# A change to a kernel

A Trainium2 kernel in raw Bass. Each change is traced through the code before it is run; then its result is given, and at the end why.

## The inputs

From the reference program:

~~~python
D_MODEL = 1024
BATCH = 1
SEQ = 256
DEPTH = 1
DEC_BATCH = 8
DEC_SEQ = 1
PAST_LEN = 1024
PAGE_SIZE = 128
N_HEADS_A = 8
HEAD_DIM_A = 64
MOBA_BLOCK = 256
MOBA_TOPK = 3
N_HEADS_B = 4
HEAD_DIM_B = 64
V_DIM_B = 2 * HEAD_DIM_B
WIDTH_A = N_HEADS_A * HEAD_DIM_A
WIDTH_B = N_HEADS_B * 2 * HEAD_DIM_B
D_IN = 3 * WIDTH_A + 3 * WIDTH_B + 2 * D_MODEL
D_FF = 2816
N_MOD = 9
Q_BLOCK = 128
RMS_EPS = 1e-6
kernel_name = "hybrid_moba_diffattn_macaron_step"
~~~

The reference program's inputs, by name, type and shape:

~~~text
x_prompt: float32 [1, 256, 1024]
x_sample: float32 [8, 1, 1024]
cache_k_moba: float32 [1, 80, 128, 8, 64]
cache_v_moba: float32 [1, 80, 128, 8, 64]
cache_k_diff: float32 [1, 80, 128, 4, 128]
cache_v_diff: float32 [1, 80, 128, 4, 128]
page_table: int32 [8, 8]
c_prompt: float32 [1, 1024]
c_sample: float32 [8, 1024]
w_ada: float32 [1, 1024, 9216]
b_ada: float32 [1, 9216]
norm_ffn1: float32 [1, 1024]
ffn1_w_gate: float32 [1, 1024, 2816]
ffn1_w_up: float32 [1, 1024, 2816]
ffn1_w_down: float32 [1, 2816, 1024]
norm_mix: float32 [1, 1024]
w_in: float32 [1, 1024, 5120]
qn_moba: float32 [1, 64]
kn_moba: float32 [1, 64]
qn_diff: float32 [1, 64]
kn_diff: float32 [1, 64]
lambda_q1: float32 [1, 64]
lambda_k1: float32 [1, 64]
lambda_q2: float32 [1, 64]
lambda_k2: float32 [1, 64]
subln_diff: float32 [1, 128]
w_branch_moba: float32 [1, 512, 1024]
w_branch_diff: float32 [1, 512, 1024]
w_out: float32 [1, 1024, 1024]
norm_ffn2: float32 [1, 1024]
ffn2_w_gate: float32 [1, 1024, 2816]
ffn2_w_up: float32 [1, 1024, 2816]
ffn2_w_down: float32 [1, 2816, 1024]
~~~

## The kernel

This version passes the check below. Parts that the changes do not touch are left out, as marked.

~~~python
from contextlib import ExitStack
import numpy as np
import concourse.bass as bass
from concourse import mybir
F32 = mybir.dt.float32
F32R = mybir.dt.float32r
I32 = mybir.dt.int32
ALU = mybir.AluOpType
ACT = mybir.ActivationFunctionType
AX = mybir.AxisListType
P = 128
D = 1024
KC = D // P
TP = 256
TS = 8
T = TP + TS
FF = 2816
FC = FF // P
NPAIR = FC // 2
NMOD = 9
PAST = 1024
PAGE = 128
NPG = PAST // PAGE
NPHYS = 80
EPS = 1e-6
LAM_INIT = 0.2
UNIT = 2048
SLOTS = 4
ADAC = NMOD * D // 512
KVS = 3
BIG = 1e30
W_FF1, W_DN1 = 0, 22
W_QKV, W_GATE, W_BR, W_OUT = 34, 46, 54, 58
W_FF2, W_DN2 = 62, 84
ADA_PRO = 4
def stream_plan():
    plan = []
    ada = lambda c: [("ada", c, 0), ("ada", c, 1)]
    for c in range(ADA_PRO):
        plan += ada(c)
    for i in range(NPAIR):
        plan += [("w", W_FF1 + 2 * i)] + ada(ADA_PRO + i) + [("w", W_FF1 + 2 * i + 1)]
    for i in range(3):
        plan += [("w", W_DN1 + 4 * i + u) for u in range(4)] + ada(ADA_PRO + NPAIR + i)
    plan += [("w", n) for n in range(W_QKV, W_DN2 + 12)]
    return plan
PLAN = stream_plan()
def slots():
    where, fills, before = {}, {}, {}
    last = [None] * SLOTS
    age, count = list(range(-SLOTS, 0)), [0] * SLOTS
    for i, key in enumerate(PLAN):
        lent = key[0] == "w" and W_GATE <= key[1] < W_OUT
        s = min(range(SLOTS - 1 if lent else SLOTS), key=lambda j: age[j])
        age[s] = i
        count[s] += 1
        where[key], fills[key], before[key] = s, count[s], last[s]
        last[s] = key
    return where, fills, before
WHERE, FILLS, BEFORE = slots()
LENT = SLOTS - 1
LENT_LAST = max(n for kind, n, *_ in PLAN if kind == "w" and n < W_GATE and WHERE[(kind, n)] == LENT)
def slot_of(key):
    return WHERE[key]
def landed(key):
    return 16 * FILLS[key]
CW = {}
def _columns():
    at = 0
    for name, w in (("ident", 128), ("blockdiag", 128), ("ones", 128), ("half", 2), ("sel9", 9), ("sel8", 8), ("perm", 128), ("sel4", 4),
                    ("negslope", 1), ("pageslope", 8), ("coef1", 1), ("coeflam", 1), ("rowA", 1), ("tri", 16),
                    ("dist", 384), ("distrow", 128), ("maskA", 512), ("maskB", 512)):
        CW[name] = (at, w)
        at += w
    return at
NCONST = _columns()
def slope_of_row(j):
    return 2.0 ** -(j + 1) if j < 8 else 2.0 ** (-2.0 * ((j - 8) // 2 + 1))
def constants():
    c = np.zeros((P, NCONST), np.float32)
    def put(name, a):
        c[:, CW[name][0]:CW[name][0] + CW[name][1]] = a
# ... lines 83 to 111 left out
class Chain:
    def __init__(self, eng, sem):
        self.eng, self.sem, self.base, self.n = eng, sem, 0, 0
    def link(self, ins):
        ins.then_inc(self.sem, 1)
        self.n += 1
        self.eng.wait_ge(self.sem, self.base + self.n)
    def enter(self, i, first, per):
        self.base, self.n, self.per = self.n + (i - first) * per, 0, per
        self.at = self.base
    def leave(self, before, count):
        assert self.n == self.per
        self.base, self.n = 0, before + count * self.per
def build(nc, A, O):
    ctx = ExitStack()
    with ctx:
        at = [((nc.sbuf_base + 31) // 32) * 32]
        end = nc.sbuf_usable_end
        def place(name, shape, dt=F32, where=None):
            size = int(np.prod(shape[1:])) * 4
            where = where if where is not None else at
            h = nc.alloc_sbuf_tensor_at(name, shape, dt, offset=where[0])
            where[0] = (where[0] + size + 31) // 32 * 32
            assert where[0] <= end, (name, where[0], end)
            return h
        def sem(name):
            return ctx.enter_context(nc.semaphore(name))
        const = place("const", [P, NCONST])
        raw_at = [at[0] + 4 * UNIT * s for s in range(SLOTS)]
        raw = [place(f"raw{s}", [P, UNIT]) for s in range(SLOTS)]
        whi = [place(f"whi{s}", [P, UNIT], F32R) for s in range(2)]
        wlo = [place(f"wlo{s}", [P, UNIT], F32R) for s in range(2)]
        x = place("x", [P, KC, T])
        hhi = place("hhi", [P, KC, T], F32R)
        hlo_at = at[0]
        hlo = place("hlo", [P, KC, T], F32R)
        mod = place("mod", [P, NMOD * KC, 9])
        par = place("par", [P, NROWS])
        adarow = place("adarow", [P, 512])
        csilu = place("csilu", [P, KC, 32])
        work_at = at[0]
        work = place("work", [P, KC, T])
        rstd = place("rstd", [P, 2, T])
        misc = place("misc", [P, 64])
        tmps = place("tmps", [P, 2, TS])
        region = at[0]
        r = [region]
        ahi = place("ahi", [P, FC, T], F32R, r)
        alo = place("alo", [P, FC, T], F32R, r)
# ... lines 161 to 172 left out
        qT = place("qT", [P, KC, T], where=r)
        kT = place("kT", [P, KC, T], where=r)
        vtok = place("vtok", [P, 2, D], where=r)
        vtoks = place("vtoks", [TS, D], where=r)
        gT = place("gT", [P, 2 * KC, T], where=r)
        stat = place("stat", [P, 64], where=r)
        sall_at = r[0]
        probT = place("probT", [P, NPG, P], where=r)
        area = r[0]
        qpad = [place(f"qpad{s}", [P, KC, 64], where=[sall_at + s * KC * 64 * 4]) for s in range(2)]
        r = [area]
        vT = [place(f"vT{p}", [P, 2, T], where=r) for p in range(2)]
        kst = place("kst", [P, 2, 256], where=r)
        ksts = place("ksts", [TS, 256], where=r)
        sqb = place("sqb", [P, 2, T], where=r)
        r = [area]
        kTs = [[place(f"kTs{a}{s}", [P, 512], where=r) for s in range(2)] for a in "AB"]
        r = [area]
        prob = place("prob", [P, PAST], where=r)
        b0 = place("b0", [P, P], where=r)
        ecur = place("ecur", [P, P], where=r)
        dcur = place("dcur", [TS, P], where=r)
        plog = [place(f"plog{h}", [P, 384], where=r) for h in range(2)]
        pts_at = r[0]
        r = [area]
        om = place("om", [P, 2, 512], where=r)
        r = [pts_at]
        pts = [place(f"pts{h}", [P, 384], where=r) for h in range(2)]
        ncur = place("ncur", [P, 1], where=r)
        ev0 = place("ev0", [P, P], where=r)
        r = [area]
        osq = place("osq", [P, 4, T], where=r)
        r = [hlo_at]
        wpad = [place(f"wpad{s}", [P, NPG, 2, 56], where=r) for s in range(2)]
        bank = ctx.enter_context(nc.psum_tensor("bank", [P, 8, 512], F32))
        def C(name, lo=0, hi=None):
            a, w = CW[name]
            return const[:, a + lo:a + (w if hi is None else hi)]
        ident = C("ident")
        s_raw = [sem(f"raw_landed{s}") for s in range(SLOTS)]
        s_rows, s_crow, s_x, s_const = sem("rows_landed"), sem("crow_landed"), sem("x_landed"), sem("const_landed")
        s_const_late = sem("late_const_landed")
        s_hi, s_lo, s_gemm = sem("hi_ready"), sem("lo_ready"), sem("gemm_done")
        s_ada, s_adarow, s_sel, s_mod = sem("ada_multiplied"), sem("adarow_ready"), sem("ada_turned"), sem("mod_ready")
        s_zero = sem("csilu_zeroed")
        s_parT, s_par, s_csilu = sem("params_turned"), sem("params_ready"), sem("csilu_ready")
        s_xT, s_xfirst = sem("x_turned"), sem("x_first")
# ... lines 220 to 232 left out
        s_sig, s_sigend = sem("gate_out"), sem("last_gates_ready")
# ... lines 234 to 239 left out
        s_ppT, s_pps, s_po, s_pout = sem("prompt_probs_turned"), sem("prompt_probs_ready"), sem("prompt_out"), sem("prompt_out_ready")
        s_samp, s_wzero, s_wpad = sem("sample_out_ready"), sem("weights_zeroed"), sem("weights_padded")
        s_osq, s_osum, s_ovar, s_orstd, s_o = sem("o_squares"), sem("o_summed"), sem("o_variance"), sem("o_rstd"), sem("o_ready")
        s_mix = sem("mix_ready")
        s_yT, s_ys, s_yout = sem("y_turned"), sem("y_staged"), sem("y_stored")
        s_vch, s_ach = sem("vector_steps"), sem("scalar_steps")
# ... lines 246 to 249 left out
        def km(w):
            return w[0].rearrange("(k p) n -> p k n", p=P)
        def ff_block(w, i):
            return km(w)[:, :, bass.ds(i * 256, 256)]
# ... lines 254 to 268 left out
        def half_view(tensor, key, t):
            n = key[1]
            nk, w = (KC, 256) if W_FF1 <= n < W_DN1 or W_FF2 <= n < W_DN2 else fixed_block(n)[1:]
            return tensor[:, 0:nk * w].rearrange("p (k n) -> p k n", k=nk)[:, :, t * w // 2:(t + 1) * w // 2]
        def half_done(n, t):
            return 2 * n + t + 1
        CACHE_K = (A["cache_k_moba"][0].rearrange("n t h d -> n t (h d)"), A["cache_k_diff"][0].rearrange("n t h d -> n t (h d)"))
        CACHE_V = (A["cache_v_moba"][0].rearrange("n t h d -> n t (h d)"), A["cache_v_diff"][0].rearrange("n t h d -> n t (h d)"))
        def kv_slot(ab, use):
            if use % KVS < KVS - 1:
                return kv[ab][use % KVS]
            return kv_lent[ab]
        def load_half(eng, ab, cache, s, half, use):
            for q in range(4):
                g = 4 * half + q
                page = eng.value_load(A["page_table"][s:s + 1, g:g + 1], min_val=0, max_val=NPHYS - 1)
                eng.dma_start(kv_slot(ab, use)[:, q, :], cache[bass.ds(page, 1)].rearrange("a t d -> (a t) d")).then_inc(s_kv[ab][use % KVS], 16)
        def kv_landed(use):
            return 64 * (use // KVS + 1)
# ... lines 288 to 300 left out
        def chunk_of(ab, g):
            return (g + 2 * ab) % 4
        def turned_chunk(eng, ab, s, g, copy):
            eng.wait_ge(s_kTp[ab], NPG * s + g + 1)
            if NPG * s + g >= 2:
                eng.wait_ge(s_kS[ab], NPG * s + g - 1)
            copy(kTs[ab][g % 2][:, :], bank[:, 2 + 2 * (g % 2) + ab, :]).then_inc(s_kTs[ab], 1)
        def gate(eng, s, func):
            eng.wait_ge(s_gemm, half_done(W_GATE + s, 1))
            b = 2 if s == 7 else 0
            nc.scalar.activation(gT[:, 2 * s:2 * s + 2, :], bank[:, b:b + 2, 0:T], func).then_inc(s_sig, 1)
        @block.sync
        def _(sp):
            def slot_free(key, shift=0):
                prev = BEFORE[key]
                if prev is None:
                    return
                if slot_of(key) == LENT and key[0] == "w" and prev[0] == "w" and prev[1] < W_GATE <= key[1]:
                    sp.wait_ge(s_pv, 2 * (4 * TS - 1 - (4 * TS - 1 - (KVS - 1)) % KVS - 16) + 1)
                if prev[0] == "ada":
                    sp.wait_ge(s_ada, prev[1] + 1 + shift)
                else:
                    sp.wait_ge(s_lo, half_done(prev[1], 1) + 2 * shift)
            def load_ada(c, half, key, shift=0):
                slot_free(key, shift)
                src = A["w_ada"][0].rearrange("(k p) n -> p k n", p=P)[:, 4 * half:4 * half + 4, bass.ds(c * 512, 512)]
                s = slot_of(key)
                sp.dma_start(raw[s][:, :].rearrange("p (k n) -> p k n", k=4), src).then_inc(s_raw[s], 16)
            def load_w(n):
                src, nk, w = fixed_block(n)
                slot_free(("w", n))
                s = slot_of(("w", n))
                sp.dma_start(raw[s][:, 0:nk * w].rearrange("p (k n) -> p k n", k=nk), src).then_inc(s_raw[s], 16)
            def load_ff(w, i, key, shift=0):
                slot_free(key, shift)
                s = slot_of(key)
                sp.dma_start(raw[s][:, :].rearrange("p (k n) -> p k n", k=KC), ff_block(w, i)).then_inc(s_raw[s], 16)
# ... lines 338 to 340 left out
            def ff1_step(i, first, rate):
                d = i - first if rate else 0
                load_ff(gate_w[0], i, ("w", W_FF1 + 2 * first), 2 * d)
                load_ada(ADA_PRO + i, 0, ("ada", ADA_PRO + first, 0), d)
                load_ada(ADA_PRO + i, 1, ("ada", ADA_PRO + first, 1), d)
                load_ff(up_w[0], i, ("w", W_FF1 + 2 * first + 1), 2 * d)
# ... lines 347 to 375 left out
            def ff2_pair(i, key_pair, d):
                load_ff(gate_w[1], i, ("w", W_FF2 + 2 * key_pair), 2 * d)
                load_ff(up_w[1], i, ("w", W_FF2 + 2 * key_pair + 1), 2 * d)
# ... lines 379 to 394 left out
        def _(pool):
# ... lines 396 to 403 left out
            for u in range(12):
# ... lines 405 to 415 left out
                srcs = ksts[:, :] if kind == 1 else vtoks[:, f0:f0 + 256]
                pool.dma_start(dst, src).then_inc(s_rowout, 16)
                pool.dma_start(dsts, srcs).then_inc(s_rowout, 16)
            for use in range(KVS - 1, 4 * TS):
                kv_load(pool, 1, use)
        @block.scalar
        def _(a):
# ... lines 423 to 426 left out
            def hi(n, t, key=None, d=0):
                key = key or ("w", n)
                s = slot_of(key)
                a.wait_ge(s_raw[s], landed(key) + 16 * d)
                if not (isinstance(n, int) and n < 2):
                    recut = isinstance(n, int) and n in (W_BR, W_BR + 1, W_OUT, W_OUT + 1)
                    a.wait_ge(s_gemm, half_done(n, 1 if recut else t) - 4)
                nc.scalar.activation(half_view(whi[key[1] % 2], key, t), half_view(raw[s], key, t), ACT.Copy).then_inc(s_hi, 1)
            def ada_row(c):
                a.wait_ge(s_ada, c + 1)
                if not (isinstance(c, int) and c == 0):
                    a.wait_ge(s_sel, c)
                nc.scalar.activation(adarow[:, :], bank[:, 4, :], ACT.Copy).then_inc(s_adarow, 1)
            def squares(cb, ready, count):
                a.wait_ge(ready, count)
                nc.scalar.activation(work[:, 2 * cb:2 * cb + 2, :], x[:, 2 * cb:2 * cb + 2, :], ACT.Square).then_inc(s_sq, 1)
            def root(ap, ready, count, done):
                a.wait_ge(ready, count)
                nc.scalar.activation(ap, ap, ACT.Sqrt).then_inc(done, 1)
            def norm_hi(t):
                sh = 3 * t * KC
                for c in range(KC):
                    a.wait_ge(s_h, KC * t + c + 1)
                    nc.scalar.activation(hhi[:, c, 0:TP], work[:, c, 0:TP], ACT.Identity, bias=mod[:, sh + c, 0:1]).then_inc(s_hhi, 1)
            def silu(i, base, pairs):
                a.wait_ge(s_gemm, half_done(base + 2 * i, 1))
                if not (isinstance(i, int) and i + pairs == 0):
                    a.wait_ge(s_act, pairs + i)
                nc.scalar.activation(sil[:, :, :], bank[:, 0:2, 0:T], ACT.Silu).then_inc(s_sil, 1)
            def act_hi(i, pairs):
                a.wait_ge(s_act, pairs + i + 1)
                nc.scalar.activation(ahi[:, bass.ds(2 * i, 2), :], act[:, :, :], ACT.Copy).then_inc(s_ahi, 1)
            def ff_turn(i, base, pairs, key_i, d, ada):
                k = lambda u: ("w", base + 2 * key_i + u)
# ... lines 461 to 491 left out
            def y_out(cb):
                a.wait_ge(s_yT, cb + 1)
                nc.scalar.activation(yst[:, :, cb * 256:cb * 256 + 256], bank[:, 4, :].rearrange("p (a n) -> p a n", a=2), ACT.Copy).then_inc(s_ys, 1)
                nc.scalar.activation(ysts[:, cb * 256:cb * 256 + 256], bank[0:TS, 5, 0:256], ACT.Copy).then_inc(s_ys, 1)
            def down(first, ada):
                for m in range(3, 27 if ada else 24):
                    if ada and m in (12, 20):
                        ada_row(ADA_PRO + NPAIR + (m - 12) // 8)
                    if not ada and m in (14, 20):
                        y_out((m - 14) // 6)
                    if ada and m in (11, 17, 23):
                        squares((m - 11) // 6, s_xup, (m - 11) // 6 + 1)
                    hi(first + m // 2, m % 2)
# ... lines 505 to 509 left out
            def tokens(w, tk):
                ab, kind, p = w // 6, w % 6 // 2, w % 2
                a.wait_ge(s_turn, tk)
                f0 = 512 * ab + 256 * p
                if kind == 1 and tk > 1:
                    a.wait_ge(s_rowout, 32 * (tk - 1))
                dst = kst[:, :, :] if kind == 1 else vtok[:, :, f0:f0 + 256]
                dsts = ksts[:, :] if kind == 1 else vtoks[:, f0:f0 + 256]
                nc.scalar.activation(dst, bank[:, 4, :].rearrange("p (a n) -> p a n", a=2), ACT.Copy).then_inc(s_tok, 1)
                nc.scalar.activation(dsts, bank[0:TS, 5, 0:256], ACT.Copy).then_inc(s_tok, 1)
            nsq = tk = 0
            for u in range(14):
# ... lines 522 to 537 left out
                if kind < 2:
                    dst = (qT, kT)[kind]
                    nc.scalar.activation(dst[:, c0:c0 + 2, :], src, ACT.Copy)
                    if nsq:
                        a.wait_ge(s_nsum, nsq)
                    nc.scalar.activation(sqb[:, :, :], src, ACT.Square).then_inc(s_proj, 1)
                    nsq += 1
                else:
                    nc.scalar.activation(vT[p][:, :, :], src, ACT.Copy).then_inc(s_proj, 1)
            for s in range(TS):
                if s == 0:
# ... lines 549 to 563 left out
            def prompt_exp(c):
                for h in range(2):
                    a.wait_ge(s_plog, 2 * c + h + 1)
                    o = 16 * h + 16
                    nc.scalar.activation(plog[h][:, 0:128], plog[h][:, 0:128], ACT.Exp, bias=stat[:, o + 3:o + 4], accum_out=stat[:, o + 5:o + 6])
                    nc.scalar.activation(plog[h][:, 128:384], plog[h][:, 128:384], ACT.Exp, bias=stat[:, o + 4:o + 5],
                                         accum_out=stat[:, o + 6:o + 7]).then_inc(s_pexp, 1)
            a.wait_ge(s_pT, 1)
            nc.scalar.activation(probT[:, :, :], bank[:, 6:8, :].rearrange("p a (g r) -> p (a g) r", g=4), ACT.Copy).then_inc(s_pTs, 1)
            a.wait_ge(s_pTs, 1)
            a.wait_ge(s_wzero, 1)
            def pad_weights(c):
                if c >= 2:
                    a.wait_ge(s_pv, 4 * (c - 1))
                nc.scalar.activation(wpad[c % 2][:, :, :, 24:32], probT[:, :, :].rearrange("p g (a r) -> p g a r", a=2)[:, :, :, 8 * c:8 * c + 8],
                                     ACT.Copy).then_inc(s_wpad, 1)
            pad_weights(0)
            pad_weights(1)
            a.wait_ge(s_dps, 1)
            nc.scalar.activation(dcur[:, :], bank[0:TS, 3, 0:P], ACT.Copy).then_inc(s_dcur, 1)
            npp = 0
            prompt_exp(0)
            for c in range(KC):
                for h in range(2 if c < 4 else 1):
                    npp += 1
                    a.wait_ge(s_ppT, npp)
                    if c:
                        a.wait_ge(s_po, c)
                    nc.scalar.activation(pts[h][:, :], bank[:, 6 + h, 0:384], ACT.Copy).then_inc(s_pps, 1)
                if c + 1 < KC:
                    prompt_exp(c + 1)
                a.wait_ge(s_po, c + 1)
                nc.scalar.activation(qT[:, c, 0:TP], bank[:, 2, 0:TP], ACT.Copy).then_inc(s_pout, 1)
                if c + 2 < KC:
                    pad_weights(c + 2)
                if 1 <= c <= 2:
                    hi(W_BR + c - 1, 0)
                    hi(W_BR + c - 1, 1)
            a.wait_ge(s_samp, 1)
            a.wait_ge(s_pout, KC)
            nc.scalar.activation(osq[:, :, :], qT[:, 4:8, :], ACT.Square).then_inc(s_osq, 1)
            nc.scalar.activation(hhi[:, 0:4, :], qT[:, 0:4, :], ACT.Copy).then_inc(s_ohi, 1)
            nc.scalar.activation(gT[:, 12:16, :], gT[:, 12:16, :], ACT.Sigmoid).then_inc(s_sigend, 1)
            root(osq[:, :, :], s_ovar, 1, s_orstd)
            a.wait_ge(s_o, 1)
            nc.scalar.activation(hhi[:, 4:8, :], qT[:, 4:8, :], ACT.Copy).then_inc(s_ohi, 1)
            for m in range(4, 10):
                hi(W_BR + m // 2, m % 2)
            a.wait_ge(s_mix, 1)
            nc.scalar.activation(ahi[:, 0:4, :], gT[:, 0:4, :], ACT.Copy).then_inc(s_ahi, 1)
            hi(W_OUT + 1, 0)
            hi(W_OUT + 1, 1)
            a.wait_ge(s_mix, 2)
            nc.scalar.activation(ahi[:, 4:8, :], gT[:, 4:8, :], ACT.Copy).then_inc(s_ahi, 1)
            for m in range(4, 11):
                if m in (6, 8, 10):
                    squares((m - 6) // 2, s_xup, 5 + (m - 6) // 2)
                hi(W_OUT + m // 2, m % 2)
            squares(3, s_xup, 8)
            root(rstd[:, 0, :], s_var, 3, s_rstd)
            nc.scalar.activation(misc[:, 20:21], misc[:, 21:22], ACT.Silu)
            norm_hi(2)
            with a.Fori(0, NPAIR // 2) as i:
                ff_turn(2 * i, W_FF2, NPAIR, 0, i, False)
# ... lines 628 to 633 left out
        def _(v):
            ch = Chain(v, s_vch)
            dve = nc.vector
            def lo(n, t, key=None, d=0):
                key = key or ("w", n)
                s = slot_of(key)
                v.wait_ge(s_raw[s], landed(key) + 16 * d)
                v.wait_ge(s_hi, half_done(n, t))
                dve.tensor_tensor(half_view(wlo[key[1] % 2], key, t), half_view(raw[s], key, t), half_view(whi[key[1] % 2], key, t).bitcast(F32),
                                  ALU.subtract).then_inc(s_lo, 1)
            def mod_add(c):
                v.wait_ge(s_sel, c + 1)
                b = par[:, bass.ds(R_BADA + 4 * c, 4)].unsqueeze(2).broadcast_to([P, 4, 9])
                dve.tensor_tensor(mod[:, bass.ds(4 * c, 4), :], bank[:, 5, 0:36].rearrange("p (t m) -> p t m", t=4), b, ALU.add).then_inc(s_mod, 1)
            def coefficients(t, row):
                m0 = (3 * t + 1) * KC
                gain = par[:, row:row + KC].unsqueeze(2).broadcast_to([P, KC, 9])
                ch.link(dve.scalar_tensor_tensor(out=mod[:, m0:m0 + KC, :], in0=mod[:, m0:m0 + KC, :], scalar=1.0, in1=gain, op0=ALU.add, op1=ALU.mult))
            def variance(t):
                v.wait_ge(s_ssum, t + 1)
                ch.link(dve.tensor_scalar(rstd[:, 0, :], bank[:, 6, 0:T], 1.0 / D, EPS, ALU.mult, ALU.add))
                dve.reciprocal(rstd[:, 0, :], rstd[:, 0, :]).then_inc(s_var, 1)
            def norm_rows(t):
                v.wait_ge(s_rstd, t + 1)
# ... lines 658 to 664 left out
                def scaled(c):
                    dve.scalar_tensor_tensor(out=work[:, c, 0:TP], in0=x[:, c, 0:TP], scalar=mod[:, sc + c, 0:1], in1=rstd[:, 0, 0:TP],
                                             op0=ALU.mult, op1=ALU.mult).then_inc(s_h, 1)
                scaled(0)
                for c in range(KC):
# ... lines 670 to 673 left out
                    dve.scalar_tensor_tensor(out=hlo[:, c, 0:TP], in0=work[:, c, 0:TP], scalar=mod[:, sh + c, 0:1], in1=hhi[:, c, 0:TP].bitcast(F32),
                                             op0=ALU.add, op1=ALU.subtract).then_inc(s_hlo, 1)
            def act_mul(i, base, pairs):
                v.wait_ge(s_sil, pairs + i + 1)
                v.wait_ge(s_gemm, half_done(base + 2 * i + 1, 1))
                dve.tensor_tensor(act[:, :, :], sil[:, :, :], bank[:, 2:4, 0:T], ALU.mult).then_inc(s_act, 1)
            def act_lo(i, ahis):
                v.wait_ge(s_ahi, ahis + i + 1)
                dve.tensor_tensor(alo[:, bass.ds(2 * i, 2), :], act[:, :, :], ahi[:, bass.ds(2 * i, 2), :].bitcast(F32), ALU.subtract).then_inc(s_alo, 1)
            def ff_turn(i, base, pairs, ahis, key_i, d, ada):
                k = lambda u: ("w", base + 2 * key_i + u)
                lo(base + 2 * i + 1, 1, k(1), d)
                lo(base + 2 * i + 2, 0, k(2), d)
                lo(base + 2 * i + 2, 1, k(2), d)
                lo(base + 2 * i + 3, 0, k(3), d)
                act_mul(i, base, pairs)
                act_lo(i, ahis)
                if ada:
                    mod_add(ADA_PRO + i)
            def x_update(b, m0, gate):
                g = gate * KC + m0
                if x_update.n:
                    v.wait_ge(s_xup, x_update.n)
                x_update.n += 1
                for t in range(2):
                    dve.scalar_tensor_tensor(out=x[:, m0 + t, 0:TP], in0=bank[:, b + t, 0:TP], scalar=mod[:, g + t, 0:1], in1=x[:, m0 + t, 0:TP],
                                             op0=ALU.mult, op1=ALU.add)
                ch.link(dve.tensor_tensor(tmps[:, :, :], bank[:, b:b + 2, TP:T], mod[:, g:g + 2, 1:9], ALU.mult))
                dve.tensor_tensor(x[:, m0:m0 + 2, TP:T], x[:, m0:m0 + 2, TP:T], tmps[:, :, :], ALU.add).then_inc(s_xup, 1)
            x_update.n = 0
            ch.link(dve.memset(csilu[:, :, :], 0.0))
# ... lines 705 to 759 left out
            def head_variance(u):
                v.wait_ge(s_nsum, nk)
                if nk > 1:
                    v.wait_ge(s_qk, nk - 1)
                ch.link(dve.tensor_scalar(rstd[:, :, :], bank[:, 6:8, 0:T], 1.0 / 64, EPS, ALU.mult, ALU.add))
                dve.reciprocal(rstd[:, :, :], rstd[:, :, :]).then_inc(s_nvar, 1)
            def head_norm(u):
                ab, kind, p = u // 6, u % 6 // 2, u % 2
                v.wait_ge(s_nrstd, nk)
                dst = (qT, kT)[kind][:, 4 * ab + 2 * p:4 * ab + 2 * p + 2, :]
                g = 8 + 2 * kind + ab
                dve.scalar_tensor_tensor(out=dst, in0=dst, scalar=misc[:, g:g + 1], in1=rstd[:, :, :], op0=ALU.mult, op1=ALU.mult).then_inc(s_qk, 1)
# ... lines 772 to 786 left out
            def pad_q(s):
                if s >= 2:
                    for ab in range(2):
                        v.wait_ge(s_kS[ab], NPG * (s - 1))
                for h in range(2):
                    ins = dve.tensor_scalar(qpad[s % 2][:, :, 30 + h], qT[:, :, TP + s], C("half", h, h + 1), None, ALU.mult)
                ins.then_inc(s_qpad, 1)
# ... lines 794 to 837 left out
            for g in range(NPG):
                ins = dve.scalar_tensor_tensor(out=prob[:, 128 * g:128 * g + 128], in0=bank[:, 6 + g // 4, 128 * (g % 4):128 * (g % 4) + 128],
                                               scalar=stat[:, 48 + g:49 + g], in1=b0[:, :], op0=ALU.add, op1=ALU.add)
            ch.link(ins)
            ch.link(dve.tensor_reduce(stat[:, 2:3], prob[:, :], AX.X, ALU.max))
            ch.link(dve.tensor_tensor(stat[:, 2:3], stat[:, 2:3], ncur[:, :], ALU.max))
            dve.tensor_scalar(stat[:, 3:4], stat[:, 2:3], -1.0, None, ALU.mult).then_inc(s_logit, 1)
            v.wait_ge(s_prob, 1)
            ch.link(dve.tensor_tensor(stat[:, 6:7], stat[:, 4:5], stat[:, 5:6], ALU.add))
            ch.link(dve.reciprocal(stat[:, 6:7], stat[:, 6:7]))
            ch.link(dve.tensor_tensor(stat[:, 6:7], stat[:, 6:7], misc[:, 7:8], ALU.mult))
            dve.tensor_scalar(prob[:, :], prob[:, :], stat[:, 6:7], None, ALU.mult).then_inc(s_pscaled, 1)
            ch.link(dve.tensor_tensor(stat[:, 5:6], stat[:, 5:6], stat[:, 6:7], ALU.mult))
            dve.tensor_scalar(ecur[:, :], C("perm"), stat[:, 5:6], None, ALU.mult).then_inc(s_diag, 1)
            v.wait_ge(s_gemm, half_done(W_GATE + 7, 1))
            for buf in range(2):
                ins = dve.memset(wpad[buf][:, :, :, :], 0.0)
            ins.then_inc(s_wzero, 1)
            def prompt_logits(c):
                for h in range(2):
                    j = 2 * c + h
                    v.wait_ge(s_psc, j + 1)
                    o = 16 * h + 16
                    if c:
                        v.wait_ge(s_ppT, min(2 * c, 8) + max(c - 4, 0))
                    ch.link(dve.scalar_tensor_tensor(out=plog[h][:, :], in0=C("dist"), scalar=-slope_of_row(j), in1=bank[:, h, 0:384], op0=ALU.mult, op1=ALU.add))
                    ch.link(dve.tensor_reduce(stat[:, o:o + 3], plog[h][:, :].rearrange("p (a n) -> p a n", n=128), AX.X, ALU.max))
                    ch.link(dve.tensor_tensor(stat[:, o + 1:o + 2], stat[:, o + 1:o + 2], stat[:, o + 2:o + 3], ALU.max))
                    dve.tensor_scalar(stat[:, o + 3:o + 5], stat[:, o:o + 2], -1.0, None, ALU.mult).then_inc(s_plog, 1)
            prompt_logits(0)
            for c in range(KC):
                for h in range(2):
                    j = 2 * c + h
                    o = 16 * h + 16
                    v.wait_ge(s_pexp, j + 1)
                    ch.link(dve.reciprocal(stat[:, o + 8:o + 10], stat[:, o + 5:o + 7]))
                    if c >= 4 and h == 1:
                        ch.link(dve.tensor_scalar(stat[:, o + 8:o + 10], stat[:, o + 8:o + 10], misc[:, 6:7], None, ALU.mult))
                        v.wait_ge(s_pscale, j)
                    for seg, (e0, e1) in enumerate(((0, 128), (128, 384))):
                        pr = plog[h][:, e0:e1]
                        r_ = stat[:, o + 8 + seg:o + 9 + seg]
                        if c >= 4 and h == 1:
                            ins = dve.scalar_tensor_tensor(out=plog[0][:, e0:e1], in0=pr, scalar=r_, in1=plog[0][:, e0:e1], op0=ALU.mult, op1=ALU.add)
                        else:
                            ins = dve.tensor_scalar(pr, pr, r_, None, ALU.mult)
                    ins.then_inc(s_pscale, 1)
                if c + 1 < KC:
                    prompt_logits(c + 1)
                if 1 <= c <= 2:
                    lo(W_BR + c - 1, 0)
                    lo(W_BR + c - 1, 1)
                if c % 4 == 3:
                    v.wait_ge(s_pvd, c // 4 + 1)
                    if c > 3:
                        v.wait_ge(s_ext, c // 4)
                    dve.tensor_tensor(om[:, 0, :], bank[:, 4, :], C("maskA"), ALU.mult)
                    dve.tensor_tensor(om[:, 1, :], bank[:, 5, :], C("maskB"), ALU.mult).then_inc(s_om, 1)
            v.wait_ge(s_ext, 2)
            dve.tensor_copy(qT[:, :, TP:T], bank[:, 3, 0:64].rearrange("p (c s) -> p c s", c=KC)).then_inc(s_samp, 1)
            v.wait_ge(s_pout, KC)
            v.wait_ge(s_ohi, 1)
            dve.tensor_tensor(hlo[:, 0:4, :], qT[:, 0:4, :], hhi[:, 0:4, :].bitcast(F32), ALU.subtract).then_inc(s_olo, 1)
            v.wait_ge(s_osum, 1)
            ch.link(dve.tensor_scalar(osq[:, :, :], bank[:, 4:8, 0:T], 1.0 / P, EPS, ALU.mult, ALU.add))
            dve.reciprocal(osq[:, :, :], osq[:, :, :]).then_inc(s_ovar, 1)
            v.wait_ge(s_orstd, 1)
            dve.scalar_tensor_tensor(out=qT[:, 4:8, :], in0=qT[:, 4:8, :], scalar=misc[:, 12:13], in1=osq[:, :, :], op0=ALU.mult, op1=ALU.mult).then_inc(s_o, 1)
            v.wait_ge(s_ohi, 2)
            v.wait_ge(s_o, 1)
            dve.tensor_tensor(hlo[:, 4:8, :], qT[:, 4:8, :], hhi[:, 4:8, :].bitcast(F32), ALU.subtract).then_inc(s_olo, 1)
            for q in range(4):
                ab, half = q // 2, q % 2
                for m in range(4 + 2 * q, 6 + 2 * q):
                    if m < 10:
                        lo(W_BR + m // 2, m % 2)
                v.wait_ge(s_gemm, half_done(W_BR + q, 1))
                if q == 0:
                    v.wait_ge(s_sig, TS)
                if q == 3:
                    v.wait_ge(s_sigend, 1)
                g = gT[:, 8 * ab + 4 * half:8 * ab + 4 * half + 4, :]
                ins = dve.tensor_tensor(g, bank[:, 4 * half:4 * half + 4, 0:T], g, ALU.mult)
                if ab == 0:
                    ins.then_inc(s_turned_g, 1)
                else:
                    ch.link(ins)
                    ga = gT[:, 4 * half:4 * half + 4, :]
                    dve.tensor_tensor(ga, ga, g, ALU.add).then_inc(s_mix, 1)
            for half in range(2):
                v.wait_ge(s_ahi, NPAIR + half + 1)
# ... lines 929 to 947 left out
        def _(pe):
            mm = nc.tensor.matmul
            def product(b, slot, k, w, col, xh, xl, start, stop):
                wh = whi[slot][:, k * w + col:k * w + col + P]
                wl = wlo[slot][:, k * w + col:k * w + col + P]
                out = bank[:, b, 0:T]
                mm(out, wh, xh, start=start, stop=False)
                mm(out, wh, xl, start=False, stop=False)
                return mm(out, wl, xh, start=False, stop=stop)
            def block_half(b, n, parity, half, xh, xl, nk=KC, w=256, k0=0, first=True, last=True, chunks=None):
                pe.wait_ge(s_lo, half_done(n, half))
                per = w // P // 2
                for t in range(half * per, half * per + per):
                    for k in range(nk):
                        if chunks and t == 0:
                            pe.wait_ge(chunks[0], chunks[1](k))
                        ins = product(b + t, parity, k, w, t * P, xh[:, k0 + k, :], xl[:, k0 + k, :], first and k == 0, last and k == nk - 1)
                ins.then_inc(s_gemm, 1)
            def ada(c, key_c=None, d=0):
                key_c = c if key_c is None else key_c
                if not (isinstance(c, int) and c == 0):
                    pe.wait_ge(s_adarow, c)
                for half in range(2):
                    key = ("ada", key_c, half)
                    s = slot_of(key)
                    pe.wait_ge(s_raw[s], landed(key) + 16 * d)
                    for j in range(4):
                        ins = mm(bank[32 * j:32 * j + 32, 4, :], csilu[:, 4 * half + j, :], raw[s][:, 512 * j:512 * j + 512], start=(half == 0), stop=(half == 1))
                ins.then_inc(s_ada, 1)
            def ada_turn(c):
                pe.wait_ge(s_adarow, c + 1)
                if not (isinstance(c, int) and c == 0):
                    pe.wait_ge(s_mod, c)
                for t in range(4):
                    ins = mm(bank[:, 5, 9 * t:9 * t + 9], adarow[:, P * t:P * t + P], C("sel9"), start=True, stop=True)
                ins.then_inc(s_sel, 1)
            def norm_sum(t, cb):
                pe.wait_ge(s_sq, 4 * t + cb + 1)
                for c in (2 * cb, 2 * cb + 1):
                    ins = mm(bank[:, 6, 0:T], C("ones"), work[:, c, :], start=(c == 0), stop=(c == KC - 1))
                if cb == 3:
                    ins.then_inc(s_ssum, 1)
# ... lines 990 to 1007 left out
            pe.wait_ge(s_par, 2)
            mm(bank[:, 6, 0:2], C("ones"), misc[:, 2:4], start=True, stop=True).then_inc(s_lamsum, 1)
            for c in range(1, ADA_PRO):
                ada(c)
# ... lines 1012 to 1016 left out
            def ff_gate(i, n, pairs, chunks=None):
                if not (isinstance(i, int) and i + pairs == 0):
                    pe.wait_ge(s_sil, pairs + i)
                for t in range(2):
                    block_half(0, n, 0, t, hhi, hlo, chunks=chunks)
            def ff_up(i, n, pairs):
                if not (isinstance(i, int) and i + pairs == 0):
                    pe.wait_ge(s_act, pairs + i)
                for t in range(2):
                    block_half(2, n, 1, t, hhi, hlo)
            def ff1_turn(i, key_i, d, chunks=None):
                first = isinstance(i, int) and i == 0
                if not first:
                    ada(ADA_PRO + i, ADA_PRO + key_i, d)
                ff_gate(i, W_FF1 + 2 * i, 0, chunks)
                if first:
                    ada(ADA_PRO + i, ADA_PRO + key_i, d)
                else:
                    ada_turn(ADA_PRO + i)
                ff_up(i, W_FF1 + 2 * i + 1, 0)
                if first:
                    ada_turn(ADA_PRO + i)
# ... lines 1039 to 1072 left out
            def y_turn(cb):
                pe.wait_ge(s_xup, 8 + cb + 1)
                if cb:
                    pe.wait_ge(s_ys, 2 * cb)
                for t in range(2):
                    for tt in range(2):
                        nc.tensor.transpose(bank[:, 4, 256 * tt + P * t:256 * tt + P * t + P], x[:, 2 * cb + t, P * tt:P * tt + P], ident)
                    ins = nc.tensor.transpose(bank[0:TS, 5, P * t:P * t + P], x[:, 2 * cb + t, TP:T], ident)
                ins.then_inc(s_yT, 1)
# ... lines 1082 to 1122 left out
            pe.wait_ge(s_ecur, 1)
            mm(bank[:, 7, 0:1], ev0[:, :], C("ones", 0, 1), start=True, stop=True).then_inc(s_cur, 1)
            def chunk_turn(s, g):
                for ab in range(2):
                    use = 2 * s + g // 4
                    m = chunk_of(ab, g)
                    if g % 4 == 0:
                        pe.wait_ge(s_kv[ab][use % KVS], kv_landed(use))
                    if NPG * s + g >= 2:
                        pe.wait_ge(s_kTs[ab], NPG * s + g - 1)
                    b = 2 + 2 * (g % 2) + ab
                    for q in range(4):
                        ins = nc.tensor.transpose(bank[:, b, P * q:P * q + P], kv_slot(ab, use)[:, q, P * m:P * m + P], ident)
                    ins.then_inc(s_kTp[ab], 1)
            def chunk_scores(s, g):
                pe.wait_ge(s_qpad, s + 1)
                for ab in range(2):
                    m = chunk_of(ab, g)
                    at_ = 30 - (4 * s + 2 * ab)
                    pe.wait_ge(s_kTs[ab], NPG * s + g + 1)
                    mm(bank[32 * m:32 * m + 32, 6 + g // 4, :], qpad[s % 2][:, 4 * ab + m, at_:at_ + 32], kTs[ab][g % 2][:, :],
                       start=(s == 0 and g % 4 < 2), stop=(s == TS - 1 and g % 4 >= 2)).then_inc(s_kS[ab], 1)
            def gate_block(s, halves=(0, 1)):
                if s == 0:
                    pe.wait_ge(s_proj, 12)
                else:
                    pe.wait_ge(s_sig, s if s < 7 else 6)
                for t in halves:
                    block_half(2 if s == 7 else 0, W_GATE + s, (W_GATE + s) % 2, t, hhi, hlo)
# ... lines 1152 to 1169 left out
            gate_block(7)
            def prompt_scores(c):
                for h in range(2):
                    r0, r1 = 64 * h, 64 * h + 64
                    mm(bank[:, h, 0:128], qT[r0:r1, c, 0:128], kT[r0:r1, c, 0:128], start=True, stop=True)
                    mm(bank[:, h, 128:384], qT[r0:r1, c, 128:256], kT[r0:r1, c, 0:256], start=True, stop=True).then_inc(s_psc, 1)
            pe.wait_ge(s_sig, 7)
            prompt_scores(0)
            pe.wait_ge(s_pscaled, 1)
            for g in range(NPG):
                ins = mm(bank[:, 6 + g // 4, P * (g % 4):P * (g % 4) + P], prob[:, P * g:P * g + P], C("perm"), start=True, stop=True)
            ins.then_inc(s_pT, 1)
            pe.wait_ge(s_diag, 1)
            pe.wait_ge(s_sig, TS)
            mm(bank[0:TS, 3, 0:P], C("sel8"), ecur[:, :], start=True, stop=True).then_inc(s_dps, 1)
            npp = 0
            pe.wait_ge(s_pTs, 1)
            pe.wait_ge(s_dcur, 1)
            for c in range(KC):
                if c == 4:
                    pe.wait_ge(s_om, 1)
                pe.wait_ge(s_wpad, c + 1)
                w0 = 24 - 8 * (c % 4)
                for half in range(2):
                    for ab in range(2):
                        use = 16 + 2 * c + half
                        pe.wait_ge(s_kv[ab][use % KVS], kv_landed(use))
                        for q in range(4):
                            ins = mm(bank[32 * q:32 * q + 32, 4 + ab, :], wpad[c % 2][:, 4 * half + q, ab, w0:w0 + 32], kv_slot(ab, use)[:, q, :],
                                     start=(half == 0 and c % 4 == 0), stop=(half == 1 and q > 0 and c % 4 == 3))
                        ins.then_inc(s_pv, 1)
                if c % 4 == 3:
                    for ab in range(2):
                        r0 = 64 * ab + 32 * (c // 4)
                        ins = mm(bank[0:32, 4 + ab, :], dcur[:, r0:r0 + 32], vtoks[:, 512 * ab:512 * ab + 512], start=False, stop=True)
                    ins.then_inc(s_pvd, 1)
                for h in range(2 if c < 4 else 1):
                    pe.wait_ge(s_pscale, 2 * c + (h + 1 if c < 4 else 2))
                    before = npp - 1 if c < 4 else npp
                    if before > 0:
                        pe.wait_ge(s_pps, before)
                    for e in range(3):
                        ins = nc.tensor.transpose(bank[:, 6 + h, P * e:P * e + P], plog[h][:, P * e:P * e + P], ident)
                    ins.then_inc(s_ppT, 1)
                    npp += 1
                if c + 1 < KC:
                    pe.wait_ge(s_plog, 2 * c + 2)
                    prompt_scores(c + 1)
                pe.wait_ge(s_pps, npp)
                if c:
                    pe.wait_ge(s_pout, c)
                for h in range(2 if c < 4 else 1):
                    wd = 64 if c < 4 else 128
                    v0 = P * c + 64 * h
                    out = bank[64 * h:64 * h + wd, 2, :]
                    mm(out[:, 0:TP], vtok[:, 0, v0:v0 + wd], pts[h][:, 0:256], start=True, stop=False)
                    ins = mm(out[:, 128:TP], vtok[:, 1, v0:v0 + wd], pts[h][:, 256:384], start=False, stop=True)
                ins.then_inc(s_po, 1)
                if c % 4 == 3:
                    pe.wait_ge(s_om, c // 4 + 1)
                    for f in range(KC):
                        ins = mm(bank[:, 3, TS * f + c - 3:TS * f + c + 1], om[:, f // 4, P * (f % 4):P * (f % 4) + P], C("sel4"), start=True, stop=True)
                    ins.then_inc(s_ext, 1)
            pe.wait_ge(s_osq, 1)
            for q in range(4):
                ins = mm(bank[:, 4 + q, 0:T], C("ones"), osq[:, q, :], start=True, stop=True)
            ins.then_inc(s_osum, 1)
            for q in range(4):
                n = W_BR + q
                ab, half = q // 2, q % 2
                pe.wait_ge(s_olo, ab + 1)
                if q == 1:
                    pe.wait_ge(s_ovar, 1)
                if q >= 2:
                    pe.wait_ge(s_turned_g, q - 1)
                for t in range(2):
                    block_half(4 * half, n, n % 2, t, hhi, hlo, nk=4, w=512, k0=4 * ab)
            for cb in range(4):
                n = W_OUT + cb
                if cb == 0:
                    pe.wait_ge(s_mix, 1)
                if cb >= 2:
                    pe.wait_ge(s_xup, 4 + cb - 1)
                for t in range(2):
                    block_half(2 * (cb % 2), n, n % 2, t, ahi, alo, chunks=(s_alo, lambda k: NPAIR + 1 + k // 4) if cb == 0 else None)
                    if t == 0 and cb >= 2:
                        norm_sum(2, cb - 2)
            norm_sum(2, 2)
# ... lines 1258 to 1266 left out
OUTS = [("y_prompt", (1, TP, D)), ("y_sample", (TS, 1, D)),
        ("k_moba_prompt", (1, 1, TP, 8, 64)), ("v_moba_prompt", (1, 1, TP, 8, 64)),
        ("k_diff_prompt", (1, 1, TP, 4, 128)), ("v_diff_prompt", (1, 1, TP, 4, 128)),
        ("k_moba_sample", (1, TS, 1, 8, 64)), ("v_moba_sample", (1, TS, 1, 8, 64)),
        ("k_diff_sample", (1, TS, 1, 4, 128)), ("v_diff_sample", (1, TS, 1, 4, 128))]
DIRECT = ["x_prompt", "x_sample", "cache_k_moba", "cache_v_moba", "cache_k_diff", "cache_v_diff", "page_table", "w_ada",
          "ffn1_w_gate", "ffn1_w_up", "ffn1_w_down", "w_in", "w_branch_moba", "w_branch_diff", "w_out",
          "ffn2_w_gate", "ffn2_w_up", "ffn2_w_down"]
def kernel(**inputs):
# ... lines 1276 to 1287 left out
    A = {k: nc.dram_tensor(f"in_{k}", a.shape, mybir.dt.from_np(a.dtype), kind="ExternalInput").ap() for k, a in arrays.items()}
    O = {k: nc.dram_tensor(f"out_{k}", s, F32, kind="ExternalOutput").ap() for k, s in OUTS}
# ... lines 1290 to 1293 left out
~~~

## The check

Each version is built for the chip and then run in the instruction-level simulator with its race detector on. The run must end, and the outputs must be finite and agree with the reference within bounds. A version can fail by a data race, a semaphore race, a deadlock, NaN or inf, wrong values, a read of memory that it has not written, or a refusal by the build. The simulator fills memory that was never written with NaN and refuses most reads of bytes that still belong to an earlier tile. The race detector takes semaphore waits and drains, with what follows from them, as order. Queue order serves between TensorE's matmuls and transposes, except in the row-tile case below; on another engine it does not order a compute instruction's write after an earlier compute instruction's read, whatever the distance. It also counts as data races, when nothing orders them, two engines on one PSUM bank and 32-partition quadrant, reads included; two matmuls from different row tiles of one tiling mode into one bank and quadrant; and two Pool instructions in which different Q7 cores both read or both write the same 16 partitions, the cores being counted from each operand's start partition. A wait on an engine's compute instruction covers its earlier compute instructions. Most reads of SBUF or PSUM bytes last written under another tensor's name are refused, padding included.

## Change 1, to the kernel above

~~~diff
--- before.py
+++ after.py
@@ -142,6 +142,7 @@
         whi = [place(f"whi{s}", [P, UNIT], F32R) for s in range(2)]
         wlo = [place(f"wlo{s}", [P, UNIT], F32R) for s in range(2)]
         x = place("x", [P, KC, T])
+        hhi_at = at[0]
         hhi = place("hhi", [P, KC, T], F32R)
         hlo_at = at[0]
         hlo = place("hlo", [P, KC, T], F32R)
@@ -200,8 +201,7 @@
         pts = [place(f"pts{h}", [P, 384], where=r) for h in range(2)]
         ncur = place("ncur", [P, 1], where=r)
         ev0 = place("ev0", [P, P], where=r)
-        r = [area]
-        osq = place("osq", [P, 4, T], where=r)
+        osq = place("osq", [P, 4, T], where=[hhi_at + 4 * T * 4])
         r = [hlo_at]
         wpad = [place(f"wpad{s}", [P, NPG, 2, 56], where=r) for s in range(2)]
         bank = ctx.enter_context(nc.psum_tensor("bank", [P, 8, 512], F32))
@@ -593,7 +593,10 @@
                 if c + 1 < KC:
                     prompt_exp(c + 1)
                 a.wait_ge(s_po, c + 1)
-                nc.scalar.activation(qT[:, c, 0:TP], bank[:, 2, 0:TP], ACT.Copy).then_inc(s_pout, 1)
+                ins = nc.scalar.activation(qT[:, c, 0:TP], bank[:, 2, 0:TP], ACT.Copy)
+                if c >= 4:
+                    ins = nc.scalar.activation(osq[:, c - 4, 0:TP], bank[:, 2, 0:TP], ACT.Square)
+                ins.then_inc(s_pout, 1)
                 if c + 2 < KC:
                     pad_weights(c + 2)
                 if 1 <= c <= 2:
@@ -601,14 +604,15 @@
                     hi(W_BR + c - 1, 1)
             a.wait_ge(s_samp, 1)
             a.wait_ge(s_pout, KC)
-            nc.scalar.activation(osq[:, :, :], qT[:, 4:8, :], ACT.Square).then_inc(s_osq, 1)
+            nc.scalar.activation(osq[:, :, TP:T], qT[:, 4:8, TP:T], ACT.Square).then_inc(s_osq, 1)
             nc.scalar.activation(hhi[:, 0:4, :], qT[:, 0:4, :], ACT.Copy).then_inc(s_ohi, 1)
-            nc.scalar.activation(gT[:, 12:16, :], gT[:, 12:16, :], ACT.Sigmoid).then_inc(s_sigend, 1)
-            root(osq[:, :, :], s_ovar, 1, s_orstd)
+            root(osq[:, :, :], s_ovar, 5, s_orstd)
             a.wait_ge(s_o, 1)
             nc.scalar.activation(hhi[:, 4:8, :], qT[:, 4:8, :], ACT.Copy).then_inc(s_ohi, 1)
             for m in range(4, 10):
                 hi(W_BR + m // 2, m % 2)
+                if m == 7:
+                    nc.scalar.activation(gT[:, 12:16, :], gT[:, 12:16, :], ACT.Sigmoid).then_inc(s_sigend, 1)
             a.wait_ge(s_mix, 1)
             nc.scalar.activation(ahi[:, 0:4, :], gT[:, 0:4, :], ACT.Copy).then_inc(s_ahi, 1)
             hi(W_OUT + 1, 0)
@@ -864,6 +868,10 @@
                     ch.link(dve.tensor_reduce(stat[:, o:o + 3], plog[h][:, :].rearrange("p (a n) -> p a n", n=128), AX.X, ALU.max))
                     ch.link(dve.tensor_tensor(stat[:, o + 1:o + 2], stat[:, o + 1:o + 2], stat[:, o + 2:o + 3], ALU.max))
                     dve.tensor_scalar(stat[:, o + 3:o + 5], stat[:, o:o + 2], -1.0, None, ALU.mult).then_inc(s_plog, 1)
+            def o_variance(cols, src, count):
+                v.wait_ge(s_osum, count)
+                ch.link(dve.tensor_scalar(cols, src, 1.0 / P, EPS, ALU.mult, ALU.add))
+                dve.reciprocal(cols, cols).then_inc(s_ovar, 1)
             prompt_logits(0)
             for c in range(KC):
                 for h in range(2):
@@ -893,14 +901,15 @@
                         v.wait_ge(s_ext, c // 4)
                     dve.tensor_tensor(om[:, 0, :], bank[:, 4, :], C("maskA"), ALU.mult)
                     dve.tensor_tensor(om[:, 1, :], bank[:, 5, :], C("maskB"), ALU.mult).then_inc(s_om, 1)
+                if c >= 5:
+                    o_variance(osq[:, c - 5, 0:TP], bank[:, 3, 128:128 + TP], c - 4)
+            o_variance(osq[:, 3, 0:TP], bank[:, 3, 128:128 + TP], 4)
             v.wait_ge(s_ext, 2)
             dve.tensor_copy(qT[:, :, TP:T], bank[:, 3, 0:64].rearrange("p (c s) -> p c s", c=KC)).then_inc(s_samp, 1)
             v.wait_ge(s_pout, KC)
             v.wait_ge(s_ohi, 1)
             dve.tensor_tensor(hlo[:, 0:4, :], qT[:, 0:4, :], hhi[:, 0:4, :].bitcast(F32), ALU.subtract).then_inc(s_olo, 1)
-            v.wait_ge(s_osum, 1)
-            ch.link(dve.tensor_scalar(osq[:, :, :], bank[:, 4:8, 0:T], 1.0 / P, EPS, ALU.mult, ALU.add))
-            dve.reciprocal(osq[:, :, :], osq[:, :, :]).then_inc(s_ovar, 1)
+            o_variance(osq[:, :, TP:T], bank[:, 3, 64:96].rearrange("p (c s) -> p c s", s=TS), 5)
             v.wait_ge(s_orstd, 1)
             dve.scalar_tensor_tensor(out=qT[:, 4:8, :], in0=qT[:, 4:8, :], scalar=misc[:, 12:13], in1=osq[:, :, :], op0=ALU.mult, op1=ALU.mult).then_inc(s_o, 1)
             v.wait_ge(s_ohi, 2)
@@ -1182,6 +1191,11 @@
             pe.wait_ge(s_diag, 1)
             pe.wait_ge(s_sig, TS)
             mm(bank[0:TS, 3, 0:P], C("sel8"), ecur[:, :], start=True, stop=True).then_inc(s_dps, 1)
+            def o_sum(c):
+                pe.wait_ge(s_pout, c + 1)
+                if c > 4:
+                    pe.wait_ge(s_ovar, c - 4)
+                mm(bank[:, 3, 128:128 + TP], C("ones"), osq[:, c - 4, 0:TP], start=True, stop=True).then_inc(s_osum, 1)
             npp = 0
             pe.wait_ge(s_pTs, 1)
             pe.wait_ge(s_dcur, 1)
@@ -1218,6 +1232,8 @@
                 pe.wait_ge(s_pps, npp)
                 if c:
                     pe.wait_ge(s_pout, c)
+                if c >= 5:
+                    o_sum(c - 1)
                 for h in range(2 if c < 4 else 1):
                     wd = 64 if c < 4 else 128
                     v0 = P * c + 64 * h
@@ -1230,16 +1246,15 @@
                     for f in range(KC):
                         ins = mm(bank[:, 3, TS * f + c - 3:TS * f + c + 1], om[:, f // 4, P * (f % 4):P * (f % 4) + P], C("sel4"), start=True, stop=True)
                     ins.then_inc(s_ext, 1)
+            o_sum(KC - 1)
             pe.wait_ge(s_osq, 1)
-            for q in range(4):
-                ins = mm(bank[:, 4 + q, 0:T], C("ones"), osq[:, q, :], start=True, stop=True)
-            ins.then_inc(s_osum, 1)
+            mm(bank[:, 3, 64:96].rearrange("p (c s) -> p c s", s=TS), C("ones"), osq[:, :, TP:T], start=True, stop=True).then_inc(s_osum, 1)
             for q in range(4):
                 n = W_BR + q
                 ab, half = q // 2, q % 2
                 pe.wait_ge(s_olo, ab + 1)
-                if q == 1:
-                    pe.wait_ge(s_ovar, 1)
+                if q == 0:
+                    pe.wait_ge(s_ovar, 5)
                 if q >= 2:
                     pe.wait_ge(s_turned_g, q - 1)
                 for t in range(2):
~~~

### Trace

1. The diff, hunk by hunk.
 - Layout: `hhi_at` is recorded, and `osq` [P,4,T] moves from `area` onto the bytes of `hhi` chunks 4 to 7.
 - Scalar loop: for c >= 4 a Square of bank 2 into `osq[:, c-4, 0:TP]` is added, and it carries `s_pout`.
 - Scalar tail: the Square covers only the columns TP:T, `root` waits for `s_ovar` 5, and the gT[12:16] Sigmoid moves after m == 7.
 - Vector: `o_variance` is added, called at the end of c = 5, 6, 7, once after the loop, and once for the sample columns.
 - TensorE: `o_sum` is added, writing bank 3 columns 128:384. It is called at c = 5, 6, 7 and after the loop. The sample sum goes to bank 3 columns 64:96. The `s_ovar` wait moves to q == 0 with count 5.

2. Layout. One chunk is 264*4 = 1056 bytes, so `osq` starts 4224 bytes into `hhi`, which is 132*32, and ends with `hhi` at 8448 bytes. No space is added. Could a reader of `hhi[4:8]` still be live at the first `osq` write? The latest readers are the gate blocks, the last being `gate_block(7)`. TensorE issues it ahead of every `s_po`, and scalar waits for `s_po` 5 before the c = 4 Square. That wait covers the earlier TensorE work.

3. Names. `osq[:, c-4, 0:TP]` is written before `o_sum(c)` reads it. The columns TP:T are written before the sample matmul. `root` reads all four chunks after all of them were written as `osq`. `hhi[:, 4:8, :]` is rewritten only after `a.wait_ge(s_o, 1)`, and the vector instruction carrying `s_o` is the last `osq` reader. The branch matmuls for ab = 1 then read it as `hhi`. The scalar Copy to `hhi[:, 0:4, :]` ends at byte 4224 and misses `osq`.

4. Bank 2. At c = 4 the Copy and the Square both read `bank[:, 2, 0:TP]`, and the second carries `s_pout` (5). TensorE at c = 5 waits for `s_pout` 5 before it writes bank 2, and that covers both reads. ScalarE may read PSUM, and the output is fp32 in SBUF, so both operands are legal.

5. Counts. `o_sum(4)` at c = 5 waits for `s_pout` 5 and raises `s_osum` to 1. Vector at the end of c = 5 waits for 1 and raises `s_ovar` to 1. `o_sum(5)` at c = 6 waits for `s_ovar` 1, `o_sum(6)` at c = 7 for 2, and `o_sum(7)` after the loop for 3. The vector calls wait for 1, 2, 3, 4 and 5.
 Could the new vector wait at c = 5 block TensorE? TensorE at c = 5 needs `s_plog` 12 and `s_pscale` 12. `prompt_logits(5)` and the c = 5 scaling supply them before `o_variance`. Scalar's `prompt_exp(6)` needs `s_plog` 14, which `prompt_logits(6)` raises before the new wait. No cycle appears.

6. Accumulation bits in bank 3. The `o_sum`, sample-sum and extraction matmuls there all have start=True and stop=True, so none of them leaves a group open. As the Trainium skill's PSUM page states, `first_mm` clears bits and not data, so the extraction columns 0:64 survive an `o_sum`, and the reverse holds too.

7. Each `o_sum` write against the preceding vector read of bank 3. `o_sum(5)` follows the first read through `s_ovar` 1, `o_sum(6)` follows the second through 2, and `o_sum(7)` follows the third through 3. These pairs are ordered.

8. The other bank 3 writer in the loop is the extraction. Does it meet a vector read? At c = 3 it does not, since no `o_variance` exists yet. At c = 7 TensorE runs `o_sum(6)` (`s_osum` 3), then the output matmuls, then `pe.wait_ge(s_om, c // 4 + 1)`, which is `s_om` >= 2, then eight matmuls into `bank[:, 3, TS*f+4:TS*f+8]`.
 Vector at c = 7 runs the mask multiply that raises `s_om` to 2, and after it `o_variance(osq[:, 2, 0:TP], bank[:, 3, 128:128 + TP], 3)`. So the instruction that releases the extraction stands before the bank 3 read in vector order.

9. Is that pair ordered in either direction?
 - Read before extraction: the read's link goes to `s_vch`, and its reciprocal makes `s_ovar` 3. The highest `s_ovar` that TensorE has waited for before the extraction is 2, in `o_sum(6)`. The value 3 is awaited only in `o_sum(7)`, which stands after it. `s_om` 2 covers vector instructions up to the mask multiply and not the later read.
 - Extraction before read: vector has waited for `s_ext` 1 (from `if c > 3`, c // 4 = 1) and for `s_osum` 3, whose increment stands before the extraction. `s_ext` 2 is awaited only after the fourth `o_variance`.
 Neither direction has an edge.

10. The columns differ, 4 to 63 against 128 to 383, but both accesses use all 128 partitions of bank 3. The Trainium skill's PSUM page says that disjoint columns of one bank and quadrant still collide, and the check counts this as a data race. Both sides become ready at nearly the same moment, since the `s_om` increment releases the extraction and the vector read is next in its queue.

11. The fourth vector read waits for `s_osum` 4, which `o_sum(7)` raises after the extraction, so it is safe. The sample matmul waits for `s_osq`, which follows `s_samp`, and so follows both the fourth read and the copy of bank 3 columns 0:64. Its output is 4 by 8 fp32 values, matching the moving `osq[:, :, TP:T]`.

12. Tail. W_BR q = 0 writes banks 0 to 3, and TensorE first waits for `s_ovar` 5, which closes the sample read of bank 3. `root` with 5 covers all chunks. The moved Sigmoid sits after the m = 7 cut, whose wait reaches W_BR+1 done. The vector q = 3 step needs `s_sigend` 1, and nothing in the cuts for m = 4 to 7 depends on q = 3, so no cycle forms.

13. Weighing: placement, naming, counts and the tail hold. The one fault is at c = 7, where the extraction matmuls write bank 3 while the third variance read of bank 3 is unordered with them. It stands in the wait structure on every schedule. The forecast is a data race by bank conflict on PSUM bank 3.

Verdict before the run: it fails with a data race (chance of passing: 4 in 100).

### Result

The version failed with a data race.

~~~text
PsumBankConflict: PSUM bank conflict (core 0): DVE READ(bank) and the earlier PE WRITE(bank) both use PSUM bank 3, partitions 0-31, and nothing orders them: the earlier instruction is PE instruction #3759 and engine DVE is only synchronized with PE instructions through #3750.
Prior Instruction I-11140 :  PE Matmult out=[dt.float32@bank_set+1588:[[4096, 128], [1, 4]]] in=[dt.float32@const_49_set+531:[[2099, 128], [1, 4]], dt.float32@om_109_set+768:[[1024, 128], [1, 128]]] start_tensor_calc=True stop_tensor_calc=True tile_size=(128, 128) tile_position=(0, 0) 
Current Instruction I-7265 : DVE TensorScalarPtr wait:S[o_summed]>=3 out=[dt.float32@osq_114_set+528:[[1056, 128], [1, 256]]] in=[dt.float32@bank_set+1664:[[4096, 128], [1, 256]], 0.0078125, 0.000001] op0=AluOpType.mult reverse0=False op1=AluOpType.add reverse1=False apply_transpose=False is_tensor_scalar_addr=False is_scalar_tensor_tensor=False is_tensor_tensor_scan=False negate_second_output=False  update:S[vector_steps]++1
~~~

## Trying a fix

Steps 8 to 10 found this. The DVE READ in the message, waiting for o_summed >= 3, is the third `o_variance` at c = 7. PE Matmult #3759 is an extraction into bank 3, and DVE is synchronized with PE only through #3750. TensorE must wait for `s_ovar` 3 before extracting.

~~~diff
--- before.py
+++ after.py
@@ -1244,4 +1244,6 @@
                 if c % 4 == 3:
                     pe.wait_ge(s_om, c // 4 + 1)
+                    if c > 3:
+                        pe.wait_ge(s_ovar, c - 4)
                     for f in range(KC):
                         ins = mm(bank[:, 3, TS * f + c - 3:TS * f + c + 1], om[:, f // 4, P * (f % 4):P * (f % 4) + P], C("sel4"), start=True, stop=True)
~~~

At c = 7 the new wait asks for `s_ovar` 3, whose reciprocal follows the linked bank 3 read, so all eight extraction matmuls come after it. Vector needs `s_pvd` 2, `s_ext` 1 and `s_osum` 3 to get there, all raised by TensorE before the wait, so no cycle forms. At c = 3 nothing is added. No count or address changes. The remaining risk is a later fault in the tail that this race hid; the printed waits show none. Chance of passing: 90 in 100.

The patched version passed the check.

The pass confirms that bank 3's conflict at c = 7 is gone and that no fault behind it fails the check; the patched version was not run on a chip. The patch cures the fault. It holds the last extraction until the third variance and its reciprocal have ended; the order with the read is what was missing. Calling `o_variance` ahead of the two mask multiplies at c = 7 would by the printed waits also order the pair (not run), since `s_om` 2 would then cover the read.

## Why change 1 failed

The deciding rule is one PSUM bank and quadrant for two unordered engines, whatever the columns. The check states the bank and the quadrant, and the Trainium skill's PSUM page adds the columns. That page reports hardware error 1004 and mostly wrong read data when such accesses overlap, so the result on a chip can be wrong too (not run). Before the change the sums went to banks 4 to 7 after the loop, and vector's copy from bank 3 waited for `s_ext` 2.

The trace in hindsight. The forecast was right, by the real cause. Steps 8 and 9 decided it, and step 10 supplied the bank rule. Recounted: offset 4224, columns 4 to 63, `s_ovar` 2 in `o_sum(6)`, and `half_done(W_BR + 3, 1) - 4` = 112 = `half_done(W_BR + 1, 1)` all hold. The verdict rested on no left-out line. The patched version keeps the `osq` placement, the sums in bank 3, the split squares and the moved Sigmoid, so what steps 2, 3, 5, 6, 11 and 12 concluded is supported by its pass in the simulator.

To carry over. When a new sum is put into spare columns of a PSUM bank, pair each access to them with every access by another engine to that bank and quadrant, and look for a wait that orders the pair in one direction or the other. A semaphore raised before a read does not cover that read.
